# A change to a kernel

A Trainium2 kernel in Tile. Each change is traced through the code before it is run; then its result is given, and at the end why.

## The inputs

From the reference program:

~~~python
D_MODEL = 1024
BATCH = 1
SEQ = 512
DEPTH = 1
GRID_W = 64
CTX_LEN = 256
D_MIX = D_MODEL
HEAD_DIM = 64
RW_W = D_MIX // 4
RW_H = RW_W // HEAD_DIM
RW_DH = HEAD_DIM
RW_LW = 64
RW_LA = 64
RW_LG = 128
NA_W = D_MIX // 2
NA_H = NA_W // HEAD_DIM
NA_KR = 8
NA_KC = 16
SC_W = D_MIX - RW_W - NA_W
SC_K = 3
PEER_H = 8
PEER_NKEYS = 128
PEER_N = PEER_NKEYS * PEER_NKEYS
PEER_DQ = 256
PEER_TOPK = 16
PEER_CHUNK = 128
NORM_EPS = 1e-6
GN_EPS = 64e-5
NEG_INF = -1e30
IN_SPLITS = (RW_W, RW_W, RW_W, 2 * RW_LW, 2 * RW_LA, RW_LG, NA_W, NA_W, NA_W, SC_W, SC_W, SC_W)
D_IN = sum(IN_SPLITS)
DEPTH_2 = 2
MEM_LEN = 256
ROPE_THETA = 10000.0
BLOCK = 128
SWA_HEADS = 8
SWA_KV_HEADS = 2
SWA_WINDOW = 128
MLA_HEADS = 8
MLA_Q_RANK = 384
MLA_KV_RANK = 256
MLA_NOPE_DIM = 64
MLA_ROPE_DIM = 32
MLA_V_DIM = 64
A_Q = SWA_HEADS * HEAD_DIM
A_KV = SWA_KV_HEADS * HEAD_DIM
EVEN_IN = A_Q + 2 * A_KV + MLA_Q_RANK + MLA_KV_RANK + MLA_ROPE_DIM
DIL_HEADS = D_MODEL // HEAD_DIM
X_HEADS = 4
def setup_inputs(seed=0):
    out = dict(first_inputs(seed))
    for name, value in second_inputs(seed + 1).items():
        if name != "x":
            out[name + "_2"] = value
    return out
def setup_inputs(seed=0):
    import zlib
    import numpy as np
    out = dict(_drawn_inputs(seed))
    spreads = {}
    factors = {'norm1_g': 6.08,
     'norm2_g': 8.0,
     'rw_w_up': 8.0,
     'rw_a0': 8.0,
     'rw_a_up': 2.726,
     'rw_k_k': 8.0,
     'rw_k_a': 8.0,
     'rw_lnx_g': 8.0,
     'na_rpb': 8.0,
     'l0_mix_norm_2': 8.0,
     'l0_sinks_2': 8.0,
     'l0_q_norm_2': 8.0,
     'l0_kv_norm_2': 8.0,
     'l0_x_norm_2': 8.0,
     'l0_mem_norm_2': 8.0,
     'l0_ffn_norm_2': 6.38,
     'l1_mix_norm_2': 8.0,
     'l1_x_norm_2': 8.0,
     'l1_mem_norm_2': 8.0,
     'l1_ffn_norm_2': 19.692,
     'final_norm_2': 7.886}
    for name, (base, spread) in spreads.items():
        noise = np.random.default_rng([zlib.crc32(name.encode()), seed]).standard_normal(out[name].shape)
        drawn = base * np.exp(spread * noise) if base else spread * noise
        out[name] = jnp.asarray(drawn.astype(out[name].dtype))
    for name, factor in factors.items():
        out[name] = (out[name] * factor).astype(out[name].dtype)
    return out
~~~

## The kernel

This version passes the check below. Parts that the changes do not touch are left out, as marked.

~~~python
import math
from contextlib import ExitStack
import numpy as np
import concourse.bass as bass
from concourse import mybir
F32 = mybir.dt.float32
F32R = mybir.dt.float32r
I32 = mybir.dt.int32
AF = mybir.ActivationFunctionType
ALU = mybir.AluOpType
P = 128
S = 512
D = 1024
KD = 8
EPS = 1e-6
NEG = -1e30
FFN_T = 22
class Em:
    def __init__(self, nc, tc, es, ins):
        self.nc, self.tc, self.ins = nc, tc, ins
        self.es = es
        self.cp = es.enter_context(tc.tile_pool(name="cp", bufs=1))
        self.wp = es.enter_context(tc.tile_pool(name="wp", bufs=1))
# ... lines 24 to 29 stand in the diff
    def psum(self, tag, shape=(P, 512)):
        bufs = {"mm": 2, "s": 2, "t": 2, "o": 2}[tag]
        return self.ps.tile(list(shape), F32, tag=tag, bufs=bufs, name=self.name("ps" + tag))
    def const(self, name, ap, shape, dt=F32, pool=None):
        t = (pool or self.cp).tile(list(shape), dt, tag=name, name=name)
        self.nc.sync.dma_start(out=t, in_=ap)
        return t
    def alloc_x(self):
        xp = self.es.enter_context(self.tc.tile_pool(name="xp", bufs=1, side="right"))
        self.x = xp.tile([P, KD, S], F32, name="x")
        return self.x
    def split(self, hi, lo, src, scale=None, eng=None):
        nc = self.nc
        if scale is None:
            nc.scalar.copy(hi, src)
            (eng or nc.vector).tensor_tensor(out=lo, in0=src, in1=hi.bitcast(F32), op=ALU.subtract)
        else:
            nc.scalar.activation(out=hi, in_=src, func=AF.Copy, scale=scale)
            nc.vector.scalar_tensor_tensor(out=lo, in0=src, scalar=scale, in1=hi.bitcast(F32),
                                           op0=ALU.mult, op1=ALU.subtract)
    def load_w(self, src, w, eng=None):
        nc = self.nc
        raw = self.wp.tile([P, 1024], F32, tag="wraw", bufs=3, name=self.name("wraw"))
        hi = self.wp.tile([P, 1024], F32R, tag="whi", bufs=2, name=self.name("whi"))
        lo = self.wp.tile([P, 1024], F32R, tag="wlo", bufs=2, name=self.name("wlo"))
        nc.sync.dma_start(out=raw[:, :w], in_=src)
        self.split(hi[:, :w], lo[:, :w], raw[:, :w], eng=eng)
        return hi, lo
    def mm3(self, out, whi, wlo, hhi, hlo, first, last):
        nc = self.nc
        nc.tensor.matmul(out, whi, hhi, start=first, stop=False)
        nc.tensor.matmul(out, whi, hlo, start=False, stop=False)
        nc.tensor.matmul(out, wlo, hhi, start=False, stop=last)
    def linear_g(self, wd, tiles, kd, hh, hl, evac, N=S, group=1, lo_eng=None, tags=("mm",)):
        for i, n in enumerate(tiles):
            hi, lo = self.load_w(wd[n], group * kd * P, lo_eng)
            for g in range(group):
                acc = self.psum(tags[(i * group + g) % len(tags)])
# ... lines 68 to 77 stand in the diff
    def sum_squares(self, x, kd, T, scale=None, parts=None, single=False):
        nc = self.nc
        if MERGE and not single and kd > 2:
            acc = parts[0] if parts else self.wp.tile([P, S], F32, tag="ssq0", bufs=1, name=self.name("ssq"))[:, :T]
            for k in range(kd):
                xk = x[k] if isinstance(x, list) else x[:, k, :]
                sc = 1.0 if scale is None else scale[:, k:k + 1]
                if k == 0:
                    nc.scalar.activation(out=acc, in_=xk, func=AF.Square, scale=sc)
                    continue
                sq = self.wp.tile([P, S], F32, tag="sq", bufs=2, name=self.name("sq"))
                nc.scalar.activation(out=sq[:, :T], in_=xk, func=AF.Square, scale=sc)
                eng = nc.vector if k >= kd - MERGE else nc.gpsimd
                eng.tensor_tensor(out=acc, in0=acc, in1=sq[:, :T], op=ALU.add)
            return [acc]
        h = (kd + 1) // 2
        if parts is None:
            parts = [self.wp.tile([P, S], F32, tag=f"ssq{j}", bufs=1, name=self.name("ssq"))[:, :T] for j in range(2)]
        for k in range(kd):
            j = 0 if k < h else 1
            eng = (nc.gpsimd, nc.vector)[j]
            xk = x[k] if isinstance(x, list) else x[:, k, :]
            sc = 1.0 if scale is None else scale[:, k:k + 1]
            if k in (0, h):
                nc.scalar.activation(out=parts[j], in_=xk, func=AF.Square, scale=sc)
                continue
            sq = self.wp.tile([P, S], F32, tag="sq", bufs=2, name=self.name("sq"))
            nc.scalar.activation(out=sq[:, :T], in_=xk, func=AF.Square, scale=sc)
            if single and k == kd - 1:
                return parts + [sq[:, :T]]
# ... lines 108 to 115 left out
    def rstd(self, ssq, n, T, rs_bc, rs_tok, want_psum=False):
        nc = self.nc
        nb = T // P
# ... lines 119 to 122 left out
        for parts in (ssq[:2], ssq[2:]):
# ... lines 124 to 126 left out
            for b in range(nb):
# ... lines 128 to 130 left out
            if first is None and len(ssq) > 2:
                first = tmp[:, 3, :nb]
                nc.vector.tensor_scalar(out=first, in0=st[:, :nb], scalar1=1.0 / n, scalar2=EPS, op0=ALU.mult, op1=ALU.add)
        self.rsqrt(rs_tok[:, :nb], st[:, :nb], 1.0 / n, EPS, tmp, first)
        if rs_bc is not None or want_psum:
            pb = self.psum("t")
            for b in range(nb):
# ... lines 138 to 161 left out
    def softmax_pv_g(self, s, nk, bias, scale, vs, dv, out, sink=None):
# ... lines 163 to 178 left out
        nb = nk // P
        for b in range(nb):
# ... lines 181 to 189 left out
        for b in range(nb):
            nc.tensor.matmul(o[:, :dv], pts[:, b * P:(b + 1) * P], vs[b], start=(b == 0), stop=(b == nb - 1))
        nc.vector.tensor_scalar(out=out, in0=o[:, :dv], scalar1=st[:, 3:4], scalar2=None, op0=ALU.mult)
        yield
    def pair_unit(self, score, nk, bias, scale, vs, o, sinks=None, halves=True):
# ... lines 195 to 223 left out
        nb = nk // P
        pts = wp.tile([P, 2, 512], F32, tag="pts", bufs=2, name=self.name("pts"))
        pt = None
        for hd in range(2):
# ... lines 228 to 230 left out
            for j in range(nb):
# ... lines 232 to 234 left out
            dst = pts[:, :, :nk] if one else pts[:, hd:hd + 1, :nk]
            self.rr += 1
            if self.rr % 2:
                nc.scalar.copy(dst, pv)
            else:
                nc.vector.tensor_copy(dst, pv)
        yield
        for j in range(nb):
            for hd in range(2):
                nc.tensor.matmul(o[64 * hd:64 * hd + 64, :], vs[hd][j], pts[:, hd, j * P:(j + 1) * P], start=(j == 0),
                                 stop=(j == nb - 1))
# ... lines 246 to 257 left out
    def to_token(self, feat, nb, dst, tag="t"):
        nc = self.nc
        pt = self.psum(tag)
        for b in range(nb):
            nc.tensor.transpose(pt[:, b * P:(b + 1) * P], feat[:, b * P:(b + 1) * P], self.ident)
        nc.scalar.copy(dst, pt[:, :nb * P].rearrange("p (b f) -> p b f", f=P))
MERGE = 2
class Filler:
# ... lines 266 to 268 left out
    def run(self, n):
        self.due += n
        while self.due >= 1 and self.gens:
            if next(self.gens[0], "end") == "end":
                self.gens.pop(0)
            else:
                self.due -= 1
    def finish(self):
        while self.gens:
            self.due = 0.0
            self.run(1)
def weave(units, fill, n, flight=3):
    live, units = [], iter(units)
    while True:
        if len(live) < flight:
            u = next(units, None)
            if u is not None:
                live.append(u)
# ... lines 287 to 299 left out
    with em.tc.tile_pool(name=em.name("rope"), bufs=1) as rp:
# ... lines 301 to 331 left out
def double_norm(em, bp, x, g, gn):
# ... lines 333 to 354 left out
    for src, dst in ((r[:, 2, :], rsb), (r[:, 0, :], r1)):
# ... lines 356 to 358 left out
        nc.vector.tensor_copy(dst, pb)
# ... lines 360 to 368 left out
        em.nc.vector.tensor_tensor(out=x[:, i, :], in0=x[:, i, :], in1=ps, op=ALU.add)
# ... lines 370 to 374 left out
def rope_evac(em, ps, dst, rsb, r64):
# ... lines 376 to 381 left out
    nc.gpsimd.tensor_tensor(out=dst, in0=z, in1=r64[0], op=ALU.mult)
    nc.vector.tensor_tensor(out=zs, in0=zs, in1=r64[1], op=ALU.mult)
    nc.vector.tensor_tensor(out=dst, in0=dst, in1=zs, op=ALU.add)
# ... lines 385 to 391 left out
        em.norm(x, KD, S, V[f"l{l}_mix_norm"], hh, hl, rsb)
    with tc.tile_pool(name=em.name("ap"), bufs=1) as ap:
        em.ap = ap
        if l == 0:
            even(em, ap, x, hh, hl, rsb, r64, r32, V)
        else:
            odd(em, ap, x, hh, hl, rsb, r64)
def out_half(em, wd, half, oh, ol, x):
    for n in range(8):
        hi, lo = em.load_w(wd[n, :, half * 512:half * 512 + 512], 512)
        acc = em.psum("mm")
        for k in range(4):
            c = slice(k * P, (k + 1) * P)
            em.mm3(acc, hi[:, c], lo[:, c], oh[:, k, :], ol[:, k, :], k == 0, k == 3)
            if k < 3:
                yield
        add_resid(em, x)(n, acc)
        yield
def run_all(gen):
    for _ in gen:
        pass
def odd(em, ap, x, hh, hl, rsb, r64):
    nc, ins = em.nc, em.ins
    w = ins["l1_w_qkv"]
    def project(hp, t):
        q, k = (ap.tile([P, S], F32, tag=n, bufs=2, name=em.name(n)) for n in ("q", "k"))
        vf = ap.tile([P, S], F32, tag="vf", bufs=2, name=em.name("vf"))
        vt = ap.tile([P, 4, P], F32, tag="vt", bufs=2, name=em.name("vt"))
        t[hp] = (q, k, vt)
        yield from em.linear_g(w, [hp], KD, hh, hl, lambda i, ps: rope_evac(em, ps, q, rsb, r64))
# ... lines 422 to 428 stand in the diff
        rows = (slice(0, 64), slice(64, 128))
        def score(hd, s):
            nc.tensor.matmul(s, q[rows[hd], qb * P:(qb + 1) * P], k[rows[hd], :nk], start=True, stop=True)
        yield from em.pair_unit(score, nk, [(em.dilb[:, (3 - qb) * P:], nk)], 0.125,
                                [[vt[:, b, rows[hd]] for b in range(qb + 1)] for hd in range(2)], o[:, qb * P:(qb + 1) * P])
        if qb == 3:
# ... lines 435 to 440 stand in the diff
            oh, ol = hl_tiles(em, ap, 4, S, "o")
        if hp < 7:
            fill.gens.insert(0, project(hp + 1, t))
        o = em.psum("o")
        q, k, vt = t.pop(hp)
        weave((unit(hp, qb, o, q, k, vt, oh, ol) for qb in range(4)), fill, ODDFILL)
# ... lines 447 to 452 stand in the diff
ODDFILL = 1.7
SWAFILL = 0.6
MLAFILL = 0.8
XFILL = 0.6
def even(em, ap, x, hh, hl, rsb, r64, r32, V):
    nc, ins = em.nc, em.ins
    w = ins["l0_w_in"]
    rows = (slice(0, 64), slice(64, 128))
    def rot():
        return ap.tile([P, S], F32, tag="rot", bufs=8, name=em.name("rot"))
    lat = [rot() for _ in range(5)]
    em.linear(w, [6, 7, 8, 9, 10], KD, hh, hl,
              lambda i, ps: nc.vector.tensor_tensor(out=lat[i], in0=ps, in1=rsb, op=ALU.mult), tags=("mm", "s", "o"))
    qh, ql = hl_tiles(em, ap, 3, S, "cqn")
    kh, kl = hl_tiles(em, ap, 2, S, "ckn")
    rsq = ap.tile([P, S], F32, tag="rsq", name="rsq")
    rsk = ap.tile([P, S], F32, tag="rsk", name="rsk")
    def rope32(z):
        t = ap.tile([P, S], F32, tag="rt", bufs=1, name=em.name("rt"))
        nc.vector.tensor_tensor(out=t[64:96], in0=z[96:128], in1=r32[1][96:128], op=ALU.mult)
        nc.gpsimd.tensor_tensor(out=z[64:96], in0=z[64:96], in1=r32[0][64:96], op=ALU.mult)
        nc.vector.tensor_tensor(out=z[64:96], in0=z[64:96], in1=t[64:96], op=ALU.add)
    kr = ap.tile([P, S], F32, tag="kr", name="kr")
    def ev_kr(i, ps):
        nc.vector.tensor_tensor(out=kr, in0=ps, in1=rsb, op=ALU.mult)
        rope32(kr)
    k = ap.tile([P, S], F32, tag="ka", name="ka")
    em.linear(w, [4], KD, hh, hl, lambda i, ps: rope_evac(em, ps, k, rsb, r64))
# ... lines 481 to 487 stand in the diff
    def swa_q(hp):
        q = t[hp] = ap.tile([P, S], F32, tag="q", bufs=2, name=em.name("q"))
        yield from em.linear_g(w, [hp], KD, hh, hl, lambda i, ps: rope_evac(em, ps, q, rsb, r64))
    def swa(hp, qb, o, q, oh, ol):
        lo = max(qb - 1, 0)
        nk = (qb + 1 - lo) * P
        def score(hd, s):
            nc.tensor.matmul(s, q[rows[hd], qb * P:(qb + 1) * P], k[rows[hd], lo * P:(qb + 1) * P], start=True, stop=True)
        yield from em.pair_unit(score, nk, [(em.swab[:, 256 - nk:], nk)], 0.125,
                                [[va[:, b, rows[hd]] for b in range(lo, qb + 1)] for hd in range(2)],
                                o[:, qb * P:(qb + 1) * P], sinks=[em.nsink[:, 4 * hd + hp:4 * hd + hp + 1] for hd in range(2)])
        if qb == 3:
            em.split(oh[:, hp, :], ol[:, hp, :], o)
    def mla_qkv(hp):
        ks = [rot() for _ in range(2)]
        qs = [rot() for _ in range(2)]
        vf = ap.tile([P, S], F32, tag="vf", bufs=2, name=em.name("vf"))
        vt = ap.tile([P, 4, P], F32, tag="vt", bufs=2, name=em.name("vt"))
        t[hp] = (qs, ks, vt)
        def ev_q(i, ps):
            nc.vector.tensor_tensor(out=qs[i], in0=ps, in1=rsq, op=ALU.mult)
            rope32(qs[i])
        def ev_kv(i, ps):
            if i == 0:
                for j in range(2):
                    nc.vector.tensor_tensor(out=ks[j][0:64], in0=ps[rows[j]], in1=rsk[rows[j]], op=ALU.mult)
# ... lines 514 to 520 stand in the diff
        nk = (qb + 1) * P
        def score(hd, s):
            nc.tensor.matmul(s, qs[hd][0:96, qb * P:(qb + 1) * P], ks[hd][0:96, :nk], start=True, stop=True)
        yield from em.pair_unit(score, nk, [(em.causb[:, (3 - qb) * P:], nk)], 96 ** -0.5,
                                [[vt[:, b, rows[hd]] for b in range(qb + 1)] for hd in range(2)], o[:, qb * P:(qb + 1) * P], halves=False)
        if qb == 3:
            em.split(oh[:, hp, :], ol[:, hp, :], o)
    run_all(swa_q(0))
    oh, ol = hl_tiles(em, ap, 4, S, "o")
    for hp in range(4):
        fill = Filler([swa_q(hp + 1)] if hp < 3 else [em.linear_g(w, [11], KD, hh, hl, ev_kr), mla_qkv(0)])
        o = em.psum("o")
# ... lines 533 to 538 stand in the diff
        fill = Filler([mla_qkv(hp + 1)] if hp < 3 else [])
        fill.gens.append(late)
        o = em.psum("o")
# ... lines 542 to 547 stand in the diff
    nc, tc, ins = em.nc, em.tc, em.ins
    hh, hl = hl_tiles(em, bp, KD, S, "h")
    rsb = make_rs(em, bp)
    with tc.tile_pool(name=em.name("xp"), bufs=1) as ap:
        em.ap = ap
        kt = ap.tile([P, 4, 256], F32, tag="xk", name=em.name("xk"))
        vt = ap.tile([P, 4, 2, P], F32, tag="xv", name=em.name("xv"))
        nc.sync.dma_start(out=kt, in_=em.dram["mk"][l])
        nc.sync.dma_start(out=vt, in_=em.dram["mv"][l])
        em.norm(x, KD, S, V[f"l{l}_x_norm"], hh, hl, rsb)
        oh, ol = hl_tiles(em, ap, 4, S, "o")
        t = {}
        def query(h):
            q = t[h] = ap.tile([P, S], F32, tag="q", bufs=2, name=em.name("q"))
            yield from em.linear_g(ins[f"l{l}_w_xq"], [h], KD, hh, hl,
                                   lambda i, ps: nc.vector.tensor_tensor(out=q, in0=ps, in1=rsb, op=ALU.mult))
        def unit(h, qb, q, ot):
            yield from em.attend_g([(q[:, qb * P:(qb + 1) * P], kt[:, h, :])], 256, None, P ** -0.5,
                                   [vt[:, h, b, :] for b in range(2)], P, ot[:, qb, :])
            if qb == 3:
                em.to_feature(ot, oh[:, h, :], ol[:, h, :])
        run_all(query(0))
        for h in range(4):
            fill = Filler([query(h + 1)] if h < 3 else [])
            ot = ap.tile([P, 4, P], F32, tag="ot", bufs=2, name=em.name("ot"))
            q = t.pop(h)
            weave((unit(h, qb, q, ot) for qb in range(4)), fill, XFILL)
            fill.finish()
        em.linear(ins[f"l{l}_w_xo"], range(8), 4, oh, ol, add_resid(em, x))
def ffn(em, bp, x, V, l):
# ... lines 578 to 581 left out
    with tc.tile_pool(name=em.name("fp"), bufs=1) as ap:
        HT = FFN_T // 2
        for half in range(2):
# ... lines 585 to 599 left out
            for n in range(8):
                acc = em.psum("mm")
# ... lines 602 to 610 left out
    em.nc.vector.tensor_scalar(out=t, in0=t, scalar1=m[:, 1], scalar2=m[:, 0], op0=ALU.mult, op1=ALU.add)
    em.split(hi, lo, t)
def ada_tile(em, g, n, c, dst):
    nc = em.nc
    w = em.wp.tile([P, 1024], F32, tag="wraw", bufs=3, name=em.name("adaw"))
    nc.sync.dma_start(out=w, in_=em.ins["ada_wt"][(g - 2) * 8 + n])
    b = em.adab[:, g * 8 + n:g * 8 + n + 1]
    if ADAENG[n] == "V":
        nc.vector.tensor_tensor_reduce(out=w, in0=w, in1=c, scale=1.0, scalar=b, op0=ALU.mult, op1=ALU.add, accum_out=dst[:, g, n:n + 1])
    else:
        nc.gpsimd.tensor_tensor(out=w, in0=w, in1=c, op=ALU.mult)
        nc.scalar.activation(out=w, in_=w, func=AF.Copy, accum_out=dst[:, g, n:n + 1])
        nc.vector.tensor_tensor(out=dst[:, g, n:n + 1], in0=dst[:, g, n:n + 1], in1=b, op=ALU.add)
ADAENG = "VVVVVVVV"
def ada_rest(em, cb, mod):
    for g in (2, 3, 4, 5):
        for n in range(8):
            ada_tile(em, g, n, cb, mod)
            yield
def mem_kv(em, pool, mt, rsm, V, l, hl, tiles):
    nc = em.nc
    kdst, vdst = em.dram["mk"][l], em.dram["mv"][l]
    if l not in hl:
        mh, ml = hl[l] = hl_tiles(em, pool, KD, 256, "m")
        g = V[f"l{l}_mem_norm"]
        for k in range(KD):
            em.split(mh[:, k, :], ml[:, k, :], mt[:, k, :], scale=g[:, k:k + 1])
    mh, ml = hl[l]
    for i in tiles:
        def evac(_, ps):
            z = pool.tile([P, 256], F32, tag="mz", bufs=2, name=em.name("mz"))
            nc.vector.tensor_tensor(out=z, in0=ps, in1=rsm[:, :256], op=ALU.mult)
            if i < 4:
# ... lines 644 to 651 stand in the diff
    mod = em.mod = em.cp.tile([P, 6, KD], F32, name="mod")
    with ExitStack() as es, ExitStack() as eh, ExitStack() as ec:
        op_ = es.enter_context(tc.tile_pool(name="m_out", bufs=1))
        yc = op_.tile([P, 2, S], F32, name="yconv")
        yr = op_.tile([P, 2, S], F32, name="yrw")
        cb = op_.tile([P, D], F32, name="cb")
        hp_ = eh.enter_context(tc.tile_pool(name="m_h", bufs=1, side="right"))
        hh, hl = hl_tiles(em, hp_, KD, S, "h")
        cp_ = ec.enter_context(tc.tile_pool(name="m_c", bufs=1, side="right"))
        ch, cl = hl_tiles(em, cp_, KD, 256, "c")
        with tc.tile_pool(name="m_x", bufs=1) as xp:
            cs = xp.tile([P, KD, 2], F32, name="cs")
            nc.sync.dma_start(out=cs.rearrange("p a b -> p (a b)"), in_=ins["ccol"])
            xt = xp.tile([P, KD, S], F32, name="xt")
            ct = xp.tile([P, KD, 256], F32, name="ct")
            for k in range(0, KD, 2):
                nc.sync.dma_start(out=xt[:, k:k + 2, :].rearrange("p a b -> p (a b)"), in_=ins["x"][:, k * S:(k + 2) * S])
            rs = [xp.tile([P, S], F32, name=f"rs{j}") for j in range(2)]
            ths = xp.tile([P, KD, 2], F32, name="ths")
            em.silu(cs, ths)
            em.rstd(em.sum_squares(xt, KD, S), D, S, rs[0], None)
            for k in range(KD):
                nc.gpsimd.tensor_tensor(out=xt[:, k, :], in0=xt[:, k, :], in1=rs[0], op=ALU.mult)
            pa = em.psum("o", (P, KD, 2, 2))
            m = xp.tile([P, KD, 2, 2], F32, name="m01")
            ab = em.adab.rearrange("p (g n) -> p g n", n=8)
            for k2 in range(0, KD, 2):
                w = xp.tile([P, KD, 512], F32, tag="adaw", bufs=3, name=em.name("adaw"))
                for c in range(0, KD, 4):
                    nc.sync.dma_start(out=w[:, c:c + 4, :], in_=ins["ada_pe"][k2 // 2, :, c:c + 4, :])
# ... lines 682 to 686 left out
                row = xp.tile([2, 512], F32, tag="adarow", bufs=2, name=em.name("adarow"))
                nc.scalar.copy(row, acc)
                for k in range(k2, k2 + 2):
                    for g in range(2):
                        a = (2 * (k - k2) + g) * P
                        nc.tensor.matmul(pa[:, k, g, :], row[:, a:a + P], em.ident[0:2, 0:2], start=True, stop=True)
                    nc.vector.tensor_tensor(out=m[:, k], in0=pa[:, k], in1=ab[:, 0:2, k:k + 1].to_broadcast([P, 2, 2]), op=ALU.add)
                    nc.vector.tensor_scalar(out=m[:, k, 1, :], in0=m[:, k, 1, :], scalar1=1.0, scalar2=V["norm1_g"][:, k:k + 1],
                                            op0=ALU.add, op1=ALU.mult)
                    scaled_split(em, xt[:, k, :], m[:, k, :, 0:1], hh[:, k, :], hl[:, k, :])
                if k2 == 4:
                    em.rstd(em.sum_squares(ct, KD, 256), D, 256, rs[1], None)
                    for q in range(KD):
                        nc.gpsimd.tensor_tensor(out=ct[:, q, :], in0=ct[:, q, :], in1=rs[1][:, :256], op=ALU.mult)
                    first_w = em.load_w(ins["w_in"][6], KD * P)
            late_consts()
            for k in range(KD):
                scaled_split(em, ct[:, k, :], m[:, k, :, 1:2], ch[:, k, :], cl[:, k, :])
            nc.sync.dma_start(out=cb, in_=ins["c"].partition_broadcast(P))
            em.silu(cb, em.wp.tile([P, D], F32, tag="wraw", bufs=3, name="cth"))
        with tc.tile_pool(name="m_rw", bufs=1) as rw:
            first_proj(em, rw, hh, hl, ch, cl, yc, yr, V, ec.close, ada_rest(em, cb, mod), first_w)
        eh.close()
        neighbourhood(em, yc, yr, V)
def both_g(em, n, hh, hl, ch, cl, ev_l, ev_c, w=None):
    hi, lo = w or em.load_w(em.ins["w_in"][n], KD * P)
    for (N, h, l, ev) in ((S, hh, hl, ev_l), (256, ch, cl, ev_c)):
        if ev is None:
            continue
        acc = em.psum("mm")
# ... lines 717 to 722 stand in the diff
        yield
def both(em, *a, **b):
    for _ in both_g(em, *a, **b):
        pass
def first_proj(em, rw, hh, hl, ch, cl, yc, yr, V, ctx_done, ada, first_w):
    nc, tc, ins = em.nc, em.tc, em.ins
    A = dict(hh=hh, hl=hl, ch=ch, cl=cl)
    CT = slice(0, 256)
    LT = slice(256, 768)
    r = rw.tile([P, 2, S], F32, name="r")
    k = rw.tile([P, 2, NT], F32, name="k")
    vtok = rw.tile([P, 6, 256], F32, name="vtok")
    kk = rw.tile([P, 2, NT], F32, name="kk")
    lw = rw.tile([P, NT], F32, name="lw")
    la = rw.tile([P, NT], F32, name="la")
    def cp(dst):
        return lambda ps: nc.scalar.copy(dst, ps)
    both(em, 6, ev_l=lambda ps: nc.scalar.activation(out=lw[:, LT], in_=ps, func=AF.Tanh),
         ev_c=lambda ps: nc.scalar.activation(out=lw[:, CT], in_=ps, func=AF.Tanh), w=first_w, **A)
    rope_tables(em, ins["pos"], em.misc, 2)
    both(em, 7, ev_l=cp(la[:, LT]), ev_c=cp(la[:, CT]), **A)
    for f in range(2):
        both(em, 2 + f, ev_l=cp(k[:, f, LT]), ev_c=cp(k[:, f, CT]), **A)
    def unit_kk(f):
        nc.vector.tensor_scalar(out=kk[:, f, :], in0=k[:, f, :], scalar1=V["rw_k_k"][:, f:f + 1], scalar2=None, op0=ALU.mult)
        for a in range(0, NT, 384):
            sq = em.wp.tile([P, S], F32, tag="sq", bufs=2, name=em.name("kksq"))
            nc.scalar.activation(out=sq[:, :384], in_=kk[:, f, a:a + 384], func=AF.Square)
            yield
            bc = [None]
            yield from head_rsqrt(em, rw, sq, 3, 1.0, 1e-12, bc, 0)
            nc.vector.tensor_tensor(out=kk[:, f, a:a + 384], in0=kk[:, f, a:a + 384], in1=bc[0][:, :384], op=ALU.mult)
            yield
    def value(f):
        vcx, vlt = zst()[:, :256], zst()
        yield from both_g(em, 4 + f, ev_l=cp(vlt), ev_c=cp(vcx), **A)
        nc.scalar.dma_start(out=em.dram["vr"][f], in_=vlt)
        for a, nb, src in ((0, 2, vcx), (2, 4, vlt)):
            pt = em.psum("t")
            for c in range(nb):
                nc.tensor.transpose(pt[:, c * P:(c + 1) * P], src[:, c * P:(c + 1) * P], em.ident)
            nc.scalar.copy(vtok[:, a:a + nb, f * P:(f + 1) * P], pt[:, :nb * P].rearrange("p (c f) -> p c f", f=P))
    def zst():
        return rw.tile([P, S + 2], F32, tag="zst", bufs=3, name=em.name("zst"))[:, :S]
    fill = Filler([value(f) for f in range(2)])
    weave((unit_kk(f) for f in range(2)), fill, KKFILL, flight=2)
# ... lines 769 to 777 stand in the diff
            nc.scalar.activation(out=z, in_=ps, func=AF.Copy, scale=0.125 if n < 13 else 1.0)
            if n < 17:
                nc.scalar.dma_start(out=dr["q"][n - 9] if n < 13 else dr["k"][n - 13], in_=z)
            else:
                token_major(z, 4, dr["v"], n)
        yield from both_g(em, n, ev_l=ev, ev_c=None, **A)
    def stage_c(n):
        def ev(ps):
            z = zst()
            nc.scalar.copy(z[:, :256], ps)
            if n < 17:
                nc.scalar.dma_start(out=dr["kc"][n - 13], in_=z[:, :256])
            else:
                token_major(z, 2, dr["vc"], n)
        yield from both_g(em, n, ev_l=None, ev_c=ev, **A)
    for n in range(13, 21):
        for _ in stage_c(n):
            pass
    ctx_done()
    for f in range(2):
        both(em, f, ev_l=cp(r[:, f, :]), ev_c=None, **A)
    def conv(f):
        u = rw.tile([P, S + 2], F32, tag="zst", bufs=3, name=em.name("u"))
        zb = zst()
        nc.gpsimd.memset(u[:, 0:1], 0.0)
        nc.gpsimd.memset(u[:, S + 1:S + 2], 0.0)
        yield from both_g(em, 23 + f, ev_l=cp(zb), ev_c=None, **A)
        yield from both_g(em, 25 + f, ev_l=lambda ps: nc.vector.tensor_tensor(out=u[:, 1:S + 1], in0=ps, in1=zb, op=ALU.mult),
                          ev_c=None, **A)
        w = V["sc_conv_w"]
        o = yc[:, f, :]
        nc.vector.tensor_scalar(out=o, in0=u[:, 0:S], scalar1=w[:, f:f + 1], scalar2=None, op0=ALU.mult)
        for j in (1, 2):
            nc.vector.scalar_tensor_tensor(out=o, in0=u[:, j:j + S], scalar=w[:, 2 * j + f:2 * j + f + 1], in1=o,
                                           op0=ALU.mult, op1=ALU.add)
        yield from both_g(em, 21 + f, ev_l=lambda ps: nc.vector.tensor_tensor(out=o, in0=ps, in1=o, op=ALU.mult),
                          ev_c=None, **A)
    def gate():
        sg = zst()
        def ev_g(ps):
            nc.scalar.activation(out=sg, in_=ps, func=AF.Tanh, scale=0.5)
            nc.vector.tensor_scalar(out=sg, in0=sg, scalar1=0.5, scalar2=0.5, op0=ALU.mult, op1=ALU.add)
        yield from both_g(em, 8, ev_l=ev_g, ev_c=None, **A)
        for f in range(2):
            pg = em.psum("mm")
            nc.tensor.matmul(pg, em.gup[:, f * P:(f + 1) * P], sg, start=True, stop=True)
            z = zst()
            nc.scalar.copy(z, pg)
            nc.scalar.dma_start(out=dr["gr"][f], in_=z)
            yield
    def bonus(f):
        z, t = zst(), zst()
        nc.sync.dma_start(out=z, in_=dr["vr"][f])
        nc.vector.scalar_tensor_tensor(out=t, in0=r[:, f, :], scalar=V["rw_r_k"][:, f:f + 1], in1=k[:, f, LT], op0=ALU.mult, op1=ALU.mult)
        yield
        pb = em.psum("mm")
        nc.tensor.matmul(pb, em.hsum, t, start=True, stop=True)
        nc.vector.tensor_tensor(out=z, in0=z, in1=pb, op=ALU.mult)
        nc.scalar.dma_start(out=dr["br"][f], in_=z)
        yield
    fill = Filler([stage_l(n) for n in range(9, 21)] + [conv(0), conv(1), gate(), bonus(0), bonus(1)])
    side = Filler([ada])
# ... lines 840 to 845 stand in the diff
    sq = [em.wp.tile([P, S], F32, tag="sq", bufs=2, name=em.name("gsq")) for _ in range(2)]
    ym = [yr[:, f, :] for f in range(2)]
    for f in range(2):
        nc.sync.dma_start(out=bo[f], in_=dr["br"][f])
        nc.sync.dma_start(out=ga[f], in_=dr["gr"][f])
        mu = em.psum("mm")
        nc.tensor.matmul(mu, em.hmean, yr[:, f, :], start=True, stop=True)
        nc.vector.tensor_tensor(out=ym[f], in0=yr[:, f, :], in1=mu, op=ALU.subtract)
        nc.scalar.activation(out=sq[f], in_=ym[f], func=AF.Square)
    yield
    bc = [None, None]
    for f in range(2):
        yield from head_rsqrt(em, pool, sq[f], 4, 1.0 / 64, 64e-5, bc, f)
    for f in range(2):
        nc.vector.scalar_tensor_tensor(out=ym[f], in0=bc[f], scalar=V["rw_lnx_g"][:, f:f + 1], in1=ym[f], op0=ALU.mult, op1=ALU.mult)
        nc.vector.tensor_tensor(out=ym[f], in0=ym[f], in1=bo[f], op=ALU.add)
        nc.vector.tensor_tensor(out=ym[f], in0=ym[f], in1=ga[f], op=ALU.mult)
        em.split(oh[:, f, :], ol[:, f, :], ym[f])
        yield
def head_rsqrt(em, pool, sq, nb, scale, eps, out, i):
    nc = em.nc
    st = em.psum("t")
    for b in range(nb):
        nc.tensor.matmul(st[:, 2 * b:2 * b + 2], sq[:, b * P:(b + 1) * P], em.hsel, start=True, stop=True)
    tmp = pool.tile([P, 4, 8], F32, tag="hrs", bufs=2, name=em.name("hrs"))
    em.rsqrt(tmp[:, 3, :2 * nb], st[:, :2 * nb], scale, eps, tmp)
    yield
    bc = out[i] = em.psum("t")
    wide = pool.tile([P, 2 * nb, 64], F32, tag="hwide", bufs=1, name=em.name("hwide"))
    nc.vector.tensor_copy(wide, tmp[:, 3, :2 * nb].unsqueeze(2).to_broadcast([P, 2 * nb, 64]))
    wide = wide.rearrange("p a b -> p (a b)")
    for b in range(nb):
# ... lines 878 to 883 stand in the diff
WKV_FLIGHT = 2
WGAP = 16
def wkv(em, r, k, kk, vtok, lw, la, yr, V, fill, side):
    tc = em.tc
    with tc.tile_pool(name="wkv", bufs=1, reuse_waits="tile") as wp:
        state = [None, None]
        todo = list(range(6))
        live = []
        gap = 0
        while todo or live:
            if todo and len(live) < WKV_FLIGHT and gap <= 0:
                live.append(wkv_step(em, wp, todo.pop(0), r, k, kk, vtok, lw, la, yr, V, state))
                gap = WGAP
            gap -= 1
            for g in list(live):
                if next(g, "end") == "end":
                    live.remove(g)
                fill.run(FILLW if todo or len(live) > 1 else FILLW1)
                side.run(SIDEW)
def wkv_step(em, wp, step, r, k, kk, vtok, lw, la, yr, V, state):
    nc = em.nc
    chunk = (step, 1 - step if step < 2 else 7 - step)
    NF = WKV_FLIGHT
    def tl(tag, shape, bufs=2):
        return wp.tile(shape, F32, tag=f"{tag}", bufs=bufs, name=em.name(tag))
    B2, B4, H4 = [P, 2, P], [P, 4, P], [P, 4, 64]
    fl = "p a b -> p (a b)"
    ar, nb, kb, half, tk, Br, X = {}, {}, {}, {}, {}, {}, {}
    lat = step >= 2
    cs = [slice(c * P, (c + 1) * P) for c in chunk]
# ... lines 914 to 936 left out
    for d in range(2):
        vv, a = th[d][:, 0:2, :], th[d][:, 2:4, :]
        A = ar[d] = tl("ar", [P, 2, 2, P], bufs=2 * NF)
        nbd, kbd = nb[d], kb[d] = tl("nb", B2, bufs=NBB), tl("kb", B2, bufs=NBB)
# ... lines 941 to 956 left out
    for d in range(2):
        tk[d] = tl("tk", B4, bufs=2 * NF)
        pt = em.psum("t", B4)
        for f in range(2):
            nc.tensor.transpose(pt[:, f, :], nb[d][:, f, :], em.ident)
# ... lines 962 to 964 left out
    for d in range(2):
# ... lines 966 to 982 left out
        if lat:
# ... lines 984 to 994 left out
            for j in range(2):
                rr = slice(64 * j, 64 * j + 64)
                pl = em.psum("s", B2)
                for f in range(2):
                    nc.tensor.matmul(pl[:, f, :], nb[d][rr, f, :], A[rr, f, 1, :], start=True, stop=True)
# ... lines 1000 to 1003 left out
    for j in range(2):
        pl = em.psum("s", (P, 2, 2, P))
        rr = slice(64 * j, 64 * j + 64)
        for f in range(2):
            for d in range(2):
                nc.tensor.matmul(pl[:, f, d, :], nb[d][rr, f, :], ar[d][rr, f, 0, :], start=True, stop=True)
# ... lines 1010 to 1063 left out
    T = [tl("T0", B4, bufs=NF), TT]
# ... lines 1065 to 1128 left out
def neighbourhood(em, yc, yr, V):
# ... lines 1130 to 1132 left out
    with ExitStack() as es, ExitStack() as en:
# ... lines 1134 to 1140 left out
        def w_out(ks):
            for i in range(8):
                hi, lo = em.load_w(ins["w_out"][i], KD * P)
                acc = em.psum("mm")
# ... lines 1145 to 1170 left out
                nc.sync.dma_start(out=k, in_=dr["k"][hp])
                nc.sync.dma_start(out=kc, in_=dr["kc"][hp])
                for g in range(4):
                    for b in range(2):
                        for rr in range(4):
                            nc.sync.dma_start(out=vw[rr * 32:(rr + 1) * 32, g, b, :], in_=dv[4 * b + rr, W0[g]:W0[g] + 32, fs])
                nc.sync.dma_start(out=vc, in_=dr["vc"].rearrange("(b p) f -> p b f", p=P)[:, :, fs])
                qv = q.rearrange("p (r c) -> p r c", c=64)
                kv = k.rearrange("p (r c) -> p r c", c=64)
                bs = ap.tile([P, 2, 3, 256], F32, tag="nab", bufs=2, name=em.name("nab"))
                nc.sync.dma_start(out=bs, in_=ins["na_bias"][2 * hp:2 * hp + 2].rearrange("h j p k -> p h j k"))
                o = em.psum("o")
                for g in range(4):
                    yield window(g, kc, qv, kv, vw, vc, bs, o, hp)
        def window(g, kc, qv, kv, vw, vc, bs, o, hp):
            rows = (slice(0, 64), slice(64, 128))
            qa = ap.tile([P, P], F32, tag="qa", bufs=4, name=em.name("qa"))
            nc.gpsimd.tensor_copy(qa.rearrange("p (r c) -> p r c", c=16), qv[:, :, 16 * g:16 * g + 16])
            yield
            def score(hd, s):
                r = rows[hd]
                nc.tensor.matmul(s[:, 0:256], qa[r], kv[r, :, W0[g]:W0[g] + 32], start=True, stop=True)
                nc.tensor.matmul(s[:, 256:512], qa[r], kc[r, :], start=True, stop=True)
            j = (0, 1, 1, 2)[g]
            yield from em.pair_unit(score, 512, [(lambda hd: bs[:, hd, j, :], 256), (lambda hd: zeros, 256)], 1.0,
                                    [[vw[:, g, b, r] for b in range(2)] + [vc[:, b, r] for b in range(2)] for r in rows],
                                    o[:, g * P:(g + 1) * P])
            if g == 3:
                v4 = o.rearrange("p (g r c) -> p r g c", g=4, c=16)
                hi, lo = (t[:, 2 + hp, :].rearrange("p (r g c) -> p r g c", g=4, c=16) for t in (oh, ol))
# ... lines 1201 to 1210 stand in the diff
    nc = em.nc
    hp = em.peer_es.enter_context(em.tc.tile_pool(name="p_h", bufs=1, side="right", reuse_waits="tile"))
    hh, hl = em.ph = hl_tiles(em, hp, KD, S, "h")
    gs = hp.tile([P, KD], F32, name="gs2")
    nc.vector.tensor_scalar(out=gs, in0=em.mod[:, 4, :], scalar1=1.0, scalar2=None, op0=ALU.add)
    nc.vector.tensor_tensor(out=gs, in0=gs, in1=V["norm2_g"], op=ALU.mult)
    rsb = hp.tile([P, S], F32, name="rsb2")
    em.rstd(em.sum_squares(x, KD, S), D, S, rsb, None)
    for k in range(KD):
        t = em.wp.tile([P, S], F32, tag="sq", bufs=2, name=em.name("mn"))
        nc.vector.tensor_tensor(out=t, in0=x[:, k, :], in1=rsb, op=ALU.mult)
        nc.vector.tensor_scalar(out=t, in0=t, scalar1=gs[:, k:k + 1], scalar2=em.mod[:, 3, k:k + 1], op0=ALU.mult, op1=ALU.add)
        em.split(hh[:, k, :], hl[:, k, :], t)
F16 = mybir.dt.float16
U32 = mybir.dt.uint32
MAGIC = 12582912.0
GRP = 4
NKEEP = 8
NSPILL = 80
GT = 32
ACTB = NKEEP + 3
CAND = ((0, 1, 16, 0), (1, 1, 8, 16), (2, 1, 5, 24), (3, 1, 4, 29), (4, 1, 3, 33), (5, 3, 2, 36), (8, 8, 1, 42))
def top16(em, src, vals, idx):
    nc = em.nc
    nc.vector.max(out=vals[:, 0:8], in_=src)
    nc.vector.max_index(out=idx[:, 0:8], in_max=vals[:, 0:8], in_values=src)
    nc.vector.match_replace(out=src, in_to_replace=vals[:, 0:8], in_values=src, imm_value=-3e38)
    nc.vector.max(out=vals[:, 8:16], in_=src)
    nc.vector.max_index(out=idx[:, 8:16], in_max=vals[:, 8:16], in_values=src)
def peer(em, x, V):
    nc, tc, ins = em.nc, em.tc, em.ins
    with ExitStack() as es:
# ... lines 1243 to 1245 left out
        def expert_in(i2, spill):
            hi, lo = em.load_w(ins["peer_u"][i2], D)
            acc = em.psum("mm")
# ... lines 1249 to 1270 left out
        while spilled or fresh:
            if fresh and (not spilled or len(fresh) * ns >= len(spilled) * nf):
                order.append(fresh.pop(0))
            else:
                order.append(spilled.pop(0))
# ... lines 1276 to 1278 left out
        for gi, g0 in enumerate(order):
            nxt = next((g for g in order[gi:gi + 2] if g >= NSPILL + NKEEP and g + GRP - 1 not in acts), None)
            if g0 >= NSPILL + NKEEP:
                while g0 + GRP - 1 not in acts:
# ... lines 1283 to 1287 left out
            for i2 in range(g0, g0 + GRP):
# ... lines 1289 to 1303 left out
                ws.append((vh, vl, wh, wl))
# ... lines 1305 to 1349 left out
                    (nc.gpsimd if on == "P" else nc.vector).tensor_scalar(out=e2, in0=iota, scalar1=c[:, 1, t:t + 1],
                                                                          scalar2=None, op0=ALU.is_equal)
# ... lines 1352 to 1374 left out
def route_block(em, rp, v, ix, cols, tb):
# ... lines 1376 to 1384 left out
    for (i, ni, nj, off) in CAND:
        for dst, src, eng in ((cs, vv, nc.vector), (ci, fv, nc.gpsimd)):
            o = dst[:, :, off:off + ni * nj]
# ... lines 1388 to 1453 left out
def fm(a):
    T,K=a.shape
# ... lines 1456 to 1476 left out
def const1():
# ... lines 1478 to 1483 left out
    for d in range(2):
        strict=(s<t) if d==0 else (s>t); inc=(s<=t) if d==0 else (s>=t)
        lm.append(np.concatenate([strict,inc],1).astype(np.float32))
    lev=[]; bit=[(p//(1<<e))%2 for e in range(7)]
    for e in range(1,7):
        m=1<<e
        lev.append(((s//(2*m)==t//(2*m))&((s//m)!=(t//m))).astype(np.float32))
# ... lines 1491 to 1516 left out
def layout(inp):
# ... lines 1518 to 1520 left out
    def addv(n, v):
        v = vcol(v)
        voff[n] = (sum(a.shape[1] for a in vecs), v.shape[1])
        vecs.append(v)
# ... lines 1525 to 1584 left out
        em = Em(nc, tc, es, ins)
        dp = es.enter_context(tc.tile_pool(name="dp", bufs=1, space=bass.MemoryType.DRAM))
        shapes = dict(q=(4, P, S), k=(4, P, S), kc=(4, P, 256), v=(S, S), vc=(256, S), vr=(2, P, S), br=(2, P, S), gr=(2, P, S), rope=(4, P, S), G=(S // GT, P, P, GT), act=(NSPILL, P, S), mk=(2, P, 4, 256), mv=(2, P, 4, 2, P))
        em.dram = {n: dp.tile(list(s), F32, name="st_" + n) for n, s in shapes.items()}
        em.vecs = em.const("vecs", ins["vecs"], ins["vecs"].shape)
        V = {n: em.vecs[:, a:a + b] for n, (a, b) in voff.items()}
        c = em.const("const1", ins["const1"], ins["const1"].shape)
        em.ident, em.ones, em.misc, em.iota = c[:, 0:128], c[:, 128:256], c[:, 256:264], c[:, 264:392]
        em.adab = V["ada_b"]
        em.wa0 = V["wa0"].rearrange("p (d f) -> p d f", d=2)
        em.ka = V["rw_k_a"]
        em.ka1 = em.cp.tile([P, 2], F32, name="ka1")
        nc.vector.tensor_scalar(out=em.ka1, in0=em.ka, scalar1=-1.0, scalar2=1.0, op0=ALU.mult, op1=ALU.add)
        em.yfirst = {c: True for c in range(6)}
        em.peer_es = ExitStack()
# ... lines 1600 to 1637 left out
    with em.tc.tile_pool(name="yp", bufs=1) as yp:
# ... lines 1639 to 1664 left out
~~~

## The check

Each version is built for the chip and then run in the instruction-level simulator with its race detector on. The run must end, and the outputs must be finite and agree with the reference within bounds. A version can fail by a data race, a semaphore race, a deadlock, NaN or inf, wrong values, a read of memory that it has not written, or a refusal by the build. The simulator fills memory that was never written with NaN and refuses most reads of bytes that still belong to an earlier tile. Tile gives a tile its slot at its first write; tiles of one tag take their slots in the order in which the code first writes them, while other ready work may be reordered; a deadlock over slots is found when the kernel is built. The race detector takes semaphore waits and drains, with what follows from them, as order. Queue order serves between TensorE's matmuls and transposes, except in the row-tile case below; on another engine it does not order a compute instruction's write after an earlier compute instruction's read, whatever the distance. It also counts as data races, when nothing orders them, two engines on one PSUM bank and 32-partition quadrant, reads included; two matmuls from different row tiles of one tiling mode into one bank and quadrant; and two Pool instructions in which different Q7 cores both read or both write the same 16 partitions, the cores being counted from each operand's start partition. A wait on an engine's compute instruction covers its earlier compute instructions. Most reads of SBUF or PSUM bytes last written under another tensor's name are refused, padding included.

## Change 1, to the kernel above

~~~diff
--- before.py
+++ after.py
@@ -24,6 +24,7 @@
         self.ps = es.enter_context(tc.tile_pool(name="ps", bufs=1, space=bass.MemoryType.PSUM))
         self.rr = 0
         self.uid = 0
+        self.tails = []
     def name(self, s):
         self.uid += 1
         return f"{s}_{self.uid}"
@@ -68,10 +69,17 @@
                 for k in range(kd):
                     c = slice((g * kd + k) * P, (g * kd + k + 1) * P)
                     self.mm3(acc[:, :N], hi[:, c], lo[:, c], hh[:, k, :], hl[:, k, :], k == 0, k == kd - 1)
+                    if k == 1:
+                        self.flush()
                     if k < kd - 1:
                         yield
                 evac(i * group + g, acc[:, :N])
                 yield
+    def later(self, fn):
+        self.tails.append(fn)
+    def flush(self):
+        while self.tails:
+            self.tails.pop(0)()
     def linear(self, *a, **b):
         for _ in self.linear_g(*a, **b):
             pass
@@ -422,7 +430,7 @@
         yield from em.linear_g(w, [8 + hp], KD, hh, hl, lambda i, ps: rope_evac(em, ps, k, rsb, r64))
         def ev_v(i, ps):
             nc.vector.tensor_tensor(out=vf, in0=ps, in1=rsb, op=ALU.mult)
-            em.to_token(vf, 4, vt)
+            em.later(lambda: em.to_token(vf, 4, vt))
         yield from em.linear_g(w, [16 + hp], KD, hh, hl, ev_v)
     def unit(hp, qb, o, q, k, vt, oh, ol):
         nk = (qb + 1) * P
@@ -435,6 +443,7 @@
             em.split(oh[:, hp % 4, :], ol[:, hp % 4, :], o)
     t = {}
     run_all(project(0, t))
+    em.flush()
     fill = Filler([])
     for hp in range(8):
         if hp % 4 == 0:
@@ -447,6 +456,7 @@
         if hp < 7:
             while hp + 1 not in t or fill.gens and fill.gens[0].__name__ == "project":
                 fill.run(1)
+            em.flush()
         if hp % 4 == 3:
             fill.gens.append(out_half(em, ins["l1_w_out"], hp // 4, oh, ol, x))
     fill.finish()
@@ -481,7 +491,7 @@
     vf = ap.tile([P, S], F32, tag="vf", bufs=2, name=em.name("vf"))
     va = ap.tile([P, 4, P], F32, tag="va", bufs=1, name="va")
     em.linear(w, [5], KD, hh, hl, lambda i, ps: nc.vector.tensor_tensor(out=vf, in0=ps, in1=rsb, op=ALU.mult))
-    em.to_token(vf, 4, va)
+    em.later(lambda: em.to_token(vf, 4, va))
     em.norm(lat[:3], 3, S, V["l0_q_norm"], qh, ql, rsq)
     em.norm(lat[3:], 2, S, V["l0_kv_norm"], kh, kl, rsk)
     t = {}
@@ -514,7 +524,7 @@
                     nc.gpsimd.tensor_copy(ks[j][64:96], kr[64:96])
             else:
                 nc.vector.tensor_tensor(out=vf, in0=ps, in1=rsk, op=ALU.mult)
-                em.to_token(vf, 4, vt)
+                em.later(lambda: em.to_token(vf, 4, vt))
         yield from em.linear_g(ins["l0_w_uq"], [hp], 3, qh, ql, ev_q, group=2)
         yield from em.linear_g(ins["l0_w_ukv"], [hp], 2, kh, kl, ev_kv, group=2)
     def mla(hp, qb, o, qs, ks, vt, oh, ol):
@@ -533,6 +543,7 @@
         q = t.pop(hp)
         weave((swa(hp, qb, o, q, oh, ol) for qb in range(4)), fill, SWAFILL)
         fill.finish()
+    em.flush()
     late = out_half(em, ins["l0_w_out"], 0, oh, ol, x)
     oh2, ol2 = hl_tiles(em, ap, 4, S, "o")
     for hp in range(4):
@@ -542,6 +553,7 @@
         weave((mla(hp, qb, o, *t[hp], oh2, ol2) for qb in range(4)), fill, MLAFILL)
         while fill.gens and fill.gens[0] is not late:
             fill.run(1)
+        em.flush()
     run_all(late)
     run_all(out_half(em, ins["l0_w_out"], 1, oh2, ol2, x))
 def cross(em, bp, x, V, l):
@@ -644,8 +656,10 @@
                 nc.scalar.dma_start(out=kdst[:, i, :], in_=z)
             else:
                 zt = pool.tile([P, 2, P], F32, tag="mzt", bufs=2, name=em.name("mzt"))
-                em.to_token(z, 2, zt)
-                nc.scalar.dma_start(out=vdst[:, i - 4], in_=zt)
+                def tail(i=i):
+                    em.to_token(z, 2, zt)
+                    nc.scalar.dma_start(out=vdst[:, i - 4], in_=zt)
+                em.later(tail)
         yield from em.linear_g(em.ins[f"l{l}_w_xkv"], [i], KD, mh, ml, evac, N=256)
 def first_mix(em, V, late_consts):
     nc, tc, ins = em.nc, em.tc, em.ins
@@ -717,6 +731,8 @@
         for k in range(KD):
             c = slice(k * P, (k + 1) * P)
             em.mm3(acc[:, :N], hi[:, c], lo[:, c], h[:, k, :], l[:, k, :], k == 0, k == KD - 1)
+            if k == 1:
+                em.flush()
             if k < KD - 1 and (N == S or k % 2):
                 yield
         ev(acc[:, :N])
@@ -769,9 +785,11 @@
     fill.finish()
     dr = em.dram
     def token_major(z, nb, dst, n):
-        zt = zst().rearrange("p (b f) -> p b f", f=P)
-        em.to_token(z, nb, zt[:, :nb], tag="mm")
-        nc.scalar.dma_start(out=dst.rearrange("(b p) f -> p b f", p=P)[:, :, (n - 17) * P:(n - 16) * P], in_=zt[:, :nb])
+        def tail():
+            zt = zst().rearrange("p (b f) -> p b f", f=P)
+            em.to_token(z, nb, zt[:, :nb], tag=TAILTAG)
+            nc.scalar.dma_start(out=dst.rearrange("(b p) f -> p b f", p=P)[:, :, (n - 17) * P:(n - 16) * P], in_=zt[:, :nb])
+        em.later(tail)
     def stage_l(n):
         def ev(ps):
             z = zst()
@@ -840,6 +858,7 @@
     wkv(em, r, k, kk, vtok, lw, la, yr, V, fill, side)
     side.finish()
     fill.finish()
+    em.flush()
 def recur_out(em, pool, yr, V, oh, ol):
     nc, dr = em.nc, em.dram
     bo, ga = ([pool.tile([P, S], F32, name=em.name(n)) for _ in range(2)] for n in ("bo", "ga"))
@@ -878,6 +897,7 @@
         nc.tensor.matmul(bc[:, b * P:(b + 1) * P], wide[:, b * P:(b + 1) * P], em.ident, start=True, stop=True)
     yield
 KKFILL = 1.5
+TAILTAG = "t"
 FILLW = 0.65
 FILLW1 = 2
 SIDEW = 0.2
@@ -1201,10 +1221,12 @@
                 em.split(hi, lo, v4)
         weave(units(), fill, NAFILL)
         fill.finish()
+        em.flush()
         run_all(w_out((2, 3, 4, 5)))
         en.close()
         peer_norm(em, x, V)
         run_all(mem_kv(em, mp, mt, rs, V, 1, mhl, range(MEMLATE, 8)))
+        em.flush()
 NAFILL = 1.0
 MEMLATE = 4
 def peer_norm(em, x, V):
~~~

### Trace

1. The hunks, in order.
 - `Em.__init__` gets a Python list, `tails`.
 - `linear_g` calls `flush` after the `mm3` of k == 1; `later` and `flush` are new.
 - `odd`: `to_token(vf, 4, vt)` is deferred, with flushes after `project(0)` and after each while loop.
 - `even`: the fill of `va` is deferred.
 - `mla_qkv`: the fill of `vt` is deferred, with flushes after the SWA loop and after each MLA trip.
 - `mem_kv`: the transpose into `zt` and its store are deferred.
 - `both_g`: a flush at k == 1.
 - `token_major`: tile, transposes and store are deferred, and the PSUM tag goes from "mm" to `TAILTAG`, "t".
 - `first_proj` and `neighbourhood` get closing flushes.

2. Does a closure see the wrong variables when it runs late? In `odd`, `vf` and `vt` are locals of one `project` call. In `mla_qkv` they are locals of one call. In `even`, the lambda takes `even`'s own `vf` and `va`, and `mla_qkv` shadows `vf` instead of rebinding it. In `mem_kv`, `i` is fixed by `i=i`, while `z` and `zt` are locals of one `evac` call. In `token_major`, `z, nb, dst, n` are arguments. `TAILTAG` is a module name, set before any call. Every closure holds its own tiles.

3. `odd`, first trip. `project(0)` runs three `linear_g` calls of kd 8. The v call evacuates at k = 7 and queues one tail. Nothing follows in `project`, so the explicit `em.flush()` writes `vt` of pair 0 before the weave reads it. Middle trip, hp = 3: `project(4)` sits at position 0 of the filler. It may end inside the weave, after which `out_half` runs, and that has no flush. The while loop ends and `em.flush()` runs before trip 4 pops `t[4]`. At hp = 7 no project exists and the list is empty. `vt` has bufs=2: `vt` of pair hp+1 is first written after the units of hp have been emitted, when pair hp-1 has long been read. Reads of unwritten `vt` are excluded.

4. `even`. The tail for `va` is queued after `linear(w, [5])`. The norms follow, then `run_all(swa_q(0))`, whose `linear_g` has kd 8 and flushes at k == 1. `swa` reads `va` only in the later weave. `vf` stays intact: bufs=2, and the next `vf` is that of `mla_qkv(0)`, written after the tail.

5. `mla_qkv`. The `w_ukv` call has kd 2 and group 2. For g = 0, k == 1 flushes an empty list and `evac` 0 fills `ks`. For g = 1, k == 1 flushes nothing and `evac` 1 queues the tail. Can it miss its reader? For pair 0 the SWA loop's last `fill.finish()` is followed by `em.flush()`. For pairs 1 to 3 the while loop runs until `late` leads, then flushes. `out_half` touches neither `vt` nor `vf`. At hp = 3 the filler holds only `late`, so the flush is empty. Each `vt` precedes its reads in program order, and Tile draws the dependencies from that.

6. `mem_kv`. Tiles 4 to 7 queue tails. Tail 4 runs at k == 1 of tile 5, before the evac that first writes the next `mz`, so `mz` with bufs=2 holds at most two live tiles. `mzt` tiles are first written in tail order. Tile 7 of layer 1 gets the `em.flush()` after `run_all`, while `mp` is in use there. A layer 0 call is not among the printed lines, but the printed flush after `fill.finish()` empties the list before `en.close()`. The stores into `mv` are therefore emitted before `cross` loads them.

7. `both_g` and `stage_c`. The eight calls have N = 256 and KD 8. `stage_c(17)` queues a tail, and `stage_c(18)` flushes it at k == 1. The tail of n = 20 is pending at `ctx_done()`, which closes the pool of `ch`. Does the tail read `ch`? It reads `z`, a `zst` tile of `rw`, and writes another plus `dr["vc"]`, so the close does not matter. It is flushed in `both(em, 0, ...)`.

8. The `zst` slots, bufs=3. For n = 18: z17 is live, `zt` takes a second slot in the tail, and z18 is first written at its evac. The critical trip is `conv(0)` after `stage_l(20)`. z20 is held by its tail. The memsets write `u` before `both_g(23)`, making two slots. The flush writes zt20, the third. `zb` is written at the evac of 23, when z20's transposes lie ahead in the code and can release it. Live set {z20, u, zt20} is three, and neither z20 nor zt20 needs a later tile to be released; `u` needs `zb`, which can take the slot that z20 frees. No cycle over `zst`. The `tile()` call of `zb` comes earlier than that of zt20, but the slot is taken at first write, so call order is harmless.

9. Tag "t" with two banks, now shared by the tails with `wkv_step` and, in passing code elsewhere, `head_rsqrt`. Some `wkv_step` lines that may use "t" are left out. Could a tail close a cycle? Its tile is written by four transposes of finished `z` and read by one `scalar.copy` into `zt`; its release needs no later "t" tile. If a step holds one slot over a yield and wants a second, the tail passes through the second and gives it back. If two tiles are held, their readers do not wait on the tail. In `recur_out`, `bc[0]` and `bc[1]` can both be held at a yield, but the multiplies that read them need no third "t" tile, so a waiting transpose blocks nothing they depend on. The old tag "mm" loses one user, and the pending accumulator in "mm" is untouched.

10. Transposes now fall between accumulating matmuls of another group. The Trainium skill's PSUM page says a transpose clears the written-bits of its own bank and that `first_mm` clears a whole bank per quadrant. The tail is in a "t" tile, whose bank is not the "mm" accumulator's, so no partial sum loses its bits. The copy by ScalarE reads that "t" bank only after the transposes, under Tile's own waits, and no other engine shares it.

11. Operands: `zt[:, :nb]` is a [P, nb, 128] SBUF view, as before; `nb * P` is 512 or 256, within one bank. The final `em.flush()` of `first_proj` is inside the `m_rw` scope, so `zst()` is legal there. `dr["v"]` is read only in `neighbourhood`, later.

12. Weighing: no closure reads rebound state, and every tail has a flush before its reader. The riskiest new access is the "t" tile of a `token_major` tail inside `wkv`, closed by the tail being a transient whose only reader is `nc.scalar.copy(dst, ...)`; next is the third `zst` slot at `conv(0)`, which fits. A small doubt stays over the `wkv_step` lines left out. The forecast is a pass.

Verdict before the run: it passes the check (chance of passing: 88 in 100).

### Result

The version passed the check.

## Why change 1 passed

A near version produced NaN or inf:

~~~text
NonfiniteError: st_mv_78 has 32768 nan elements, 25%
~~~

From that version to this one:

~~~diff
--- before.py
+++ after.py
@@ -657,5 +657,5 @@
             else:
                 zt = pool.tile([P, 2, P], F32, tag="mzt", bufs=2, name=em.name("mzt"))
-                def tail():
+                def tail(i=i):
                     em.to_token(z, 2, zt)
                     nc.scalar.dma_start(out=vdst[:, i - 4], in_=zt)
~~~

The weakest place is the deferred tail in `mem_kv`. `i` there is the loop variable of `for i in tiles:`, and a tail runs at k == 1 of the next tile's `linear_g`, when `i` has moved on. `def tail(i=i):` fixes the value when the closure is made; `z` and `zt` belong to one `evac` call and need no such help. Without the default, Python's late binding decides. Layer 1 runs `range(MEMLATE, 8)`, tiles 4 to 7. The tail of 4 would store to `vdst[:, 1]`, that of 5 to `vdst[:, 2]`, that of 6 to `vdst[:, 3]`, and that of 7, flushed after the loop with `i` still 7, again to `vdst[:, 3]`. `vdst[:, 0]` would never be written.

The near version's message fits exactly. One layer of `mv` has 128 x 4 x 2 x 128 = 131072 elements, and one tile 128 x 256 = 32768, which is 25%. The name `st_mv_78` points to the DRAM tile made with `"st_" + n`; the load `in_=em.dram["mv"][l]` in `cross` is the likely reader. The printed hunk differs only in `i=i`. The rule comes from the code and Python's closures; the NaN fill comes from the check. The remaining flushes put each `vt`, `va` and `zt` tail ahead of its reader.

On a chip. No chip run of this version is shown, and a pass in the simulator leaves that open.

The trace in hindsight. The forecast was right. Step 2 decided it with "`i` is fixed by `i=i`", but it ran no values, and step 12 ranked the "t" tile as riskiest instead.

Step 3 is false in its middle trip: "hp = 3 ... after which `out_half` runs". `out_half` is appended only after the flush when `hp % 4 == 3`, so it first shares the filler at hp = 4; the conclusion stands.

Step 10 cites the page too widely in "a transpose clears the written-bits of its own bank": the PSUM page says that, whatever the `first_mm` flag, for 1- or 2-byte elements, while these are fp32. The separate bank closes the point anyway.

Steps 6 and 9 rested on left-out lines, the layer 0 call of `mem_kv` and parts of `wkv_step`; the pass settles both for the simulator.

To carry over. When work in a loop is deferred as a closure, list each free name, see whether the loop rebinds it before the flush, and run the stored indices for the first and last trip to see that every destination slice is written.
